# A change to a kernel

A Trainium2 kernel in Tile. Each change is traced through the code before it is run; then its result is given, and at the end why.

## The inputs

From the reference program:

~~~python
D_MODEL = 1024
BATCH = 1
SEQ = 1024
DEPTH = 1
N_Q_HEADS = 8
N_KV_HEADS = 2
HEAD_DIM = 64
WINDOW = 128
ATTN_BLOCK = WINDOW
ROPE_THETA = 10000.0
MLSTM_HEADS = 4
MLSTM_HEAD_DIM = 128
MLSTM_CHUNK = 64
CONV_WIDTH = 4
D_FF = -(-8 * D_MODEL // (3 * 256)) * 256
NORM_EPS = 1e-6
ATTN_Q_WIDTH = N_Q_HEADS * HEAD_DIM
ATTN_KV_WIDTH = N_KV_HEADS * HEAD_DIM
MLSTM_WIDTH = MLSTM_HEADS * MLSTM_HEAD_DIM
IN_SPLIT_SIZES = (ATTN_Q_WIDTH, ATTN_KV_WIDTH, ATTN_KV_WIDTH,
                  MLSTM_WIDTH, MLSTM_WIDTH, MLSTM_WIDTH, MLSTM_WIDTH,
                  MLSTM_HEADS, MLSTM_HEADS, D_MODEL, D_MODEL)
IN_WIDTH = sum(IN_SPLIT_SIZES)
RET_HEADS = 8
DSA_HEADS = 8
RET_WIDTH = RET_HEADS * HEAD_DIM
DSA_WIDTH = DSA_HEADS * HEAD_DIM
MIX_WIDTH = RET_WIDTH + DSA_WIDTH
IDX_HEADS = 8
IDX_DIM = 64
TOPK_MAX = 256
RET_CHUNK = 128
Q_BLOCK = 128
D_FF_2 = 2816
CONV_WIDTH_2 = 3
EPS = 1e-6
_drawn_inputs = setup_inputs
def setup_inputs(seed=0):
    out = dict(first_inputs(seed))
    for name, value in second_inputs(seed + 1).items():
        if name != "x":
            out[name + "_2"] = value
    return out
def setup_inputs(seed=0):
    import zlib
    import numpy as np
    out = dict(_drawn_inputs(seed))
    spreads = {}
    factors = {'conv_b': 8.0,
     'attn_sinks': 7.722,
     'mix_norm_post_2': 4.027,
     'ffn_norm_pre_2': 3.753,
     'ffn_norm_post_2': 5.511,
     'conv_b_2': 7.57}
    for name, (base, spread) in spreads.items():
        noise = np.random.default_rng([zlib.crc32(name.encode()), seed]).standard_normal(out[name].shape)
        drawn = base * np.exp(spread * noise) if base else spread * noise
        out[name] = __import__('jax').numpy.asarray(drawn.astype(out[name].dtype))
    for name, factor in factors.items():
        out[name] = (out[name] * factor).astype(out[name].dtype)
    return out
~~~

## The kernel

This version passes the check below. Parts that the changes do not touch are left out, as marked.

~~~python
import itertools
import math
from contextlib import ExitStack
import numpy as np
import concourse.bass as bass
from concourse import mybir
F32 = mybir.dt.float32
F32R = mybir.dt.float32r
BF16 = mybir.dt.bfloat16
I32 = mybir.dt.int32
AF = mybir.ActivationFunctionType
ALU = mybir.AluOpType
AX = mybir.AxisListType
P = 128
S = 1024
D = 1024
NT = S // P
KT = D // P
NF = 22
EPS = 1e-6
HALF = 512
# ... lines 22 to 29 left out
KAPPA = 0.25 / math.sqrt(128.0)
# ... lines 31 to 37 left out
_rest = 2 * math.pi
for _i in range(5):
    _p = math.floor(_rest * 2.0 ** (5 + 8 * _i)) / 2.0 ** (5 + 8 * _i) if _i < 4 else float(np.float32(_rest))
    TWO_PI.append(_p)
# ... lines 42 to 47 left out
class Steps:
    def __init__(self):
        self.now, self.due, self.quota = 0, {}, 0.0
    def at(self, lag, fn, early=False):
        self.due.setdefault((self.now + lag, early), []).append(fn)
    def run(self, early=False):
        for fn in self.due.pop((self.now, early), []):
            fn()
class Builder:
    def __init__(self, tc, I, out, dbg=None):
        self.tc, self.nc, self.I, self.out, self.dbg = tc, tc.nc, I, out, dbg or {}
    def pool(self, es, name, bufs=1, space=None):
        kw = dict(name=name, bufs=bufs, reuse_waits="tile")
        if space is not None:
            kw["space"] = space
        return es.enter_context(self.tc.tile_pool(**kw))
    def setup(self, es):
        nc = self.nc
        self.big = self.pool(es, "big", 3)
        self.wp = self.pool(es, "wp")
        self.cp = self.pool(es, "cp")
        self.rows = self.pool(es, "rows", 3)
        self.psp = es.enter_context(self.tc.tile_pool(name="psp", bufs=8, space=bass.MemoryType.PSUM))
        self.dram = es.enter_context(self.tc.tile_pool(name="dram", bufs=1, space=bass.MemoryType.DRAM))
        self.ident = self.cp.tile([P, P], F32, name="ident")
# ... lines 73 to 79 stand in the diff
        nc.sync.dma_start(self.ccol, self.I["c"])
        self.mhalf = self.cp.tile([P, 8], F32, name="mhalf")
        nc.vector.memset(self.mhalf, -0.5)
        self.zeros = self.cp.tile([P, 8], F32, name="zeros")
        nc.vector.memset(self.zeros, 0.0)
    def ps(self):
        return self.psp.tile([P, 512], F32, tag="pa", bufs=3, name="pa")
    def pd(self):
        return self.psp.tile([P, 512], F32, tag="pd", bufs=4, name="pd")
    def bigtile(self, shape, dt):
        return self.big.tile(shape, dt, tag="big", name="big")
    def mm3(self, ps, lh, ll, rh, rl, start, stop):
        mm = self.nc.tensor.matmul
        mm(ps, lh, rh, start=start, stop=False)
        mm(ps, lh, rl, start=False, stop=False)
        mm(ps, ll, rh, start=False, stop=stop)
    def row(self, src):
        t = self.rows.tile([P, D], F32, tag="row", name="row")
        self.nc.sync.dma_start(t, src.partition_broadcast(P))
        return t
    def rstd(self, pool, ssum, n, width, eps=EPS):
        nc = self.nc
        v = pool.tile([P, width], F32, tag="rs_v", bufs=8, name="rs_v")
        nc.vector.tensor_scalar(v, ssum, 1.0 / n, eps, op0=ALU.mult, op1=ALU.add)
# ... lines 104 to 127 stand in the diff
        W = {("o", i): w for i, w in enumerate(w0)}
        src = lambda kind, i: self.I["wu"][UNITS[names.get(kind, kind)] + i]
        grow, arow, shift = rows
# ... lines 131 to 136 stand in the diff
                slot()
                steps.run()
                steps.now += 1
        def load(tb, x):
            xin = pool.tile([P, D], F32, tag="xin", bufs=2, name="xin")
            nc.sync.dma_start(xin, x[tb * P : (tb + 1) * P, :])
            return xin
        def square(x, ss):
            junk = pool.tile([P, D], BF16, tag="junk", bufs=1, name="junk")
# ... lines 146 to 167 stand in the diff
            c = slice(u * 256, (u + 1) * 256)
            nc.vector.tensor_mul(mix[:, tb, c], ps[:, :256], grow[:, c])
# ... lines 170 to 184 stand in the diff
        for tb, ps in held.items():
            part(0, tb, ps)
        first = [tb for tb in (5, 6, 7, 0, 1, 2, 3, 4) if tb not in held] if held else list(range(NT))
# ... lines 188 to 194 stand in the diff
        hidden, acc = {}, []
        rows2 = rows2()
        def gate_up(f):
            w = W["gu", f]
            prev, pss, cs = [None, None], {}, {}
            def convolve(h, j, ps):
                col = j * NF + f
                wc = [self.cols[:, C_CONV2W + i * 2 * NF + col : C_CONV2W + i * 2 * NF + col + 1] for i in range(3)]
                bc = self.cols[:, C_CONV2B + col : C_CONV2B + col + 1]
                raw = pool.tile([P, 2 + HALF], F32, tag=f"raw{j}", bufs=2, name="craw")
                if h == 0:
                    nc.gpsimd.memset(raw[:, 0:2], 0.0)
                else:
                    nc.gpsimd.tensor_copy(raw[:, 0:2], prev[j][:, HALF : HALF + 2])
                prev[j] = raw
                nc.scalar.activation(raw[:, 2:], ps, AF.Copy)
                cv = cs[j] = pool.tile([P, HALF], F32, tag=f"cv{j}", bufs=2, name="cv")
                nc.scalar.activation(cv, ps, AF.Identity, scale=wc[2], bias=bc)
                nc.vector.scalar_tensor_tensor(cv, raw[:, 1 : 1 + HALF], wc[1], cv, op0=ALU.mult, op1=ALU.add)
                nc.vector.scalar_tensor_tensor(cv, raw[:, 0:HALF], wc[0], cv, op0=ALU.mult, op1=ALU.add)
            def product(h):
                if f not in hidden:
                    hidden[f] = hid_tile([P, 2, S])
                hi, lo = (hidden[f][:, i, h * HALF : (h + 1) * HALF] for i in range(2))
                g, u = (cs[0], cs[1]) if conv else (pss[0], pss[1])
                sg = pool.tile([P, HALF], F32, tag="sg", bufs=2, name="sg")
                nc.scalar.activation(sg, g, AF.Silu)
                nc.vector.tensor_mul(sg, sg, u)
                nc.scalar.activation(hi, sg, AF.Copy)
                nc.gpsimd.tensor_tensor(out=lo, in0=sg, in1=hi.bitcast(F32), op=ALU.subtract)
            def slot(h, j, half):
                if half == 0:
                    pss[j] = self.pd()
                for k in range(4 * half, 4 * half + 4):
                    c = slice(k * 256 + j * P, k * 256 + (j + 1) * P)
                    self.mm3(pss[j], w[0][:, c], w[1][:, c], mid[h][:, 0, k, :], mid[h][:, 1, k, :], k == 0, k == KT - 1)
                if half:
                    if conv:
                        convolve(h, j, pss[j])
                    if j:
                        product(h)
            return [lambda h=h, j=j, half=half: slot(h, j, half) for h in range(2) for j in range(2) for half in range(2)]
        def down(gs, tb, c):
            if not acc:
                acc.append(self.bigtile([P, NT, D], F32))
            ps = self.pd()
            fs = [2 * g + i for g in gs for i in range(2)]
            tok = slice(tb * P, (tb + 1) * P)
            for n, f in enumerate(fs):
                w = W["dn", f // 2]
                cw = slice(f % 2 * D + c * 512, f % 2 * D + (c + 1) * 512)
                self.mm3(ps, hidden[f][:, 0, tok], hidden[f][:, 1, tok], w[0][:, cw], w[1][:, cw], n == 0, n == len(fs) - 1)
            a = acc[0][:, tb, c * 512 : (c + 1) * 512]
            if gs[0] == 0:
                nc.vector.tensor_copy(a, ps)
            else:
                nc.vector.tensor_add(a, a, ps)
# ... lines 252 to 270 stand in the diff
        for g in range(G - 1 if ahead is None else G - 2):
            n = min(NF, 2 * g + 3)
# ... lines 273 to 324 stand in the diff
        lead = [lambda tb=tb: fn(tb, self.tok_major(nxt, tb, *W[unit], 256)) for tb in range(NT)]
        for i, tb in enumerate(range(n, NT)):
            slots += [lambda tb=tb: second(tb), lead[i]]
        slots += lead[NT - n :]
        k = NT - n + 2 * n
        at = {0: lambda: fetch("dn", G - 1, (1, 2, 2, 3)), 4: lambda: fetch(*unit, (k - 4, k - 4, k - 3, k - 3)),
              k + 3: lambda: fetch(*then, range(4, 8))}
        run([(lambda i=i, s=s: (at.get(i, int)(), s())) for i, s in enumerate(slots)])
        assert not steps.due
        return nxt, W[then]
    def column_sums(self, acc):
        pss = [self.pd() for _ in range(2)]
        for k in range(KT):
            self.nc.tensor.matmul(pss[k // 4][:, k % 4 * P : (k % 4 + 1) * P], acc[:, k * P : (k + 1) * P], self.ones, start=True, stop=True)
        return pss
    def ada_rest(self, j):
        nc = self.nc
        tile = lambda: self.rows.tile([P, D], F32, tag="row", name="row")
        g = (R_GPOSTM, None, R_GPREF, R_GPOSTF)[j]
        c0 = D * (2 + j)
        acc = tile()
        nc.gpsimd.memset(acc, 0.0)
        nc.sync.dma_start(acc[0:1, :], self.I["b_ada"][:, c0 : c0 + D])
        raws = []
        for k in range(KT + 1):
            if k < KT:
                raws.append(tile())
                nc.sync.dma_start(raws[k], self.I["w_ada"][k * P : (k + 1) * P, c0 : c0 + D])
# ... lines 353 to 369 stand in the diff
        nc, I = self.nc, self.I
        xt = self.bigtile([P, KT, S], F32)
        stg = [self.bigtile([P, 4, 2048], F32) for _ in range(2)]
        acc = pool.tile([P, 2048], F32, name="ada_acc")
        ss = pool.tile([P, NT], F32, name="n1_ss")
        eps = pool.tile([P, 1], F32, name="n1_eps")
        nc.gpsimd.memset(eps, EPS)
        nc.gpsimd.memset(acc, 0.0)
        xs = []
        ada = lambda k: nc.sync.dma_start(stg[k // 4][:, k % 4, :], I["w_ada"][k * P : (k + 1) * P, 0:2048])
        for tb in range(NT):
            xin = pool.tile([P, D], F32, tag="xin", bufs=6, name="xin")
            nc.sync.dma_start(xin, I["x"][tb * P : (tb + 1) * P, :])
            xs.append(xin)
            if tb == 5:
                self.load_rope(gp)
                nc.sync.dma_start(acc[0:1, :], I["b_ada"][:, 0:2048])
            if tb >= 5:
                ada(tb - 5)
        for k in range(3, KT):
            ada(k)
        def stat(tb):
            junk = pool.tile([P, D], BF16, tag="junk", bufs=1, name="junk")
            m = ss[:, tb : tb + 1]
            nc.scalar.activation(junk, xs[tb], AF.Square, scale=D ** -0.5, accum_out=m)
            nc.gpsimd.tensor_tensor(out=m, in0=m, in1=eps, op=ALU.add)
            nc.gpsimd.tensor_tensor(out=m, in0=m, in1=self.mhalf[:, 0:1], op=ALU.pow)
        def scale(tb):
            nc.scalar.activation(xs[tb], xs[tb], AF.Copy, scale=ss[:, tb : tb + 1])
        def turn(tb):
            for g in range(2):
                ps = self.ps()
                for k in range(4):
                    kt = g * 4 + k
                    nc.tensor.transpose(ps[:, k * P : (k + 1) * P], xs[tb][:, kt * P : (kt + 1) * P], self.ident)
                nc.scalar.activation(xt[:, g * 4 : g * 4 + 4, tb * P : (tb + 1) * P], ps.rearrange("p (k t) -> p k t", k=4), AF.Copy)
        pipeline(NT, [stat, scale, turn])
        rope_rest = self.rope_tables(pool)
        halves = [slice(0, D), slice(D, 2 * D)]
        for k in range(KT):
            for c in halves if k == KT - 1 else (slice(0, 2 * D),):
                nc.vector.scalar_tensor_tensor(acc[:, c], stg[k // 4][:, k % 4, c], self.ccol[:, k : k + 1], acc[:, c], op0=ALU.mult, op1=ALU.add)
        ab = gp.tile([P, 2, KT], F32, name="n1_ab")
        for i in range(2):
            pss = self.column_sums(acc[:, halves[i]])
            for q, ps in enumerate(pss):
                c = slice(q * 4, q * 4 + 4)
                src = ps.rearrange("p (k t) -> p k t", k=4)[:, :, 0]
                if i == 0:
                    nc.vector.tensor_copy(ab[:, 1, c], src)
                else:
                    nc.vector.scalar_tensor_tensor(ab[:, 0, c], src, 1.0, self.cols[:, C_GPREM + q * 4 : C_GPREM + q * 4 + 4], op0=ALU.add, op1=ALU.mult)
        rope_rest()
        return xt, ab
    def modulate(self, xt, ab, big, h, k):
        nc = self.nc
        src = xt[:, k, h * HALF : (h + 1) * HALF]
        a, b = ab[:, 0, k : k + 1], ab[:, 1, k : k + 1]
        nc.vector.tensor_scalar(src, src, a, b, op0=ALU.mult, op1=ALU.add)
        hi = big[:, 0, k, :]
        nc.scalar.activation(hi, src, AF.Copy)
        return lambda: nc.vector.tensor_tensor(out=big[:, 1, k, :], in0=src, in1=hi.bitcast(F32), op=ALU.subtract)
    def tok_major(self, bigs, tb, wh, wl, n):
        big, tok = bigs[tb // 4], slice(tb % 4 * P, (tb % 4 + 1) * P)
        ps = self.pd()
        for k in range(KT):
            w = slice(k * n, (k + 1) * n)
            self.mm3(ps[:, :n], big[:, 0, k, tok], big[:, 1, k, tok], wh[:, w], wl[:, w], k == 0, k == KT - 1)
        return ps
    def weights_later(self, steps, src, lags, n=2048, lo_engine=None, dst=None):
        nc = self.nc
        raw = self.wp.tile([P, n], F32, tag="raw", bufs=1, name="raw")
        nc.sync.dma_start(raw, src)
        w = []
        m = n // len(lags)
        def piece(i):
            if i == 0:
                for tag in ("whi", "wlo"):
                    w.append(dst([P, n]) if dst else self.wp.tile([P, n], F32R, tag=tag, bufs=2, name=tag))
            c = slice(i * m, (i + 1) * m)
            nc.scalar.activation(w[0][:, c], raw[:, c], AF.Copy)
            (lo_engine or nc.gpsimd).tensor_tensor(out=w[1][:, c], in0=raw[:, c], in1=w[0][:, c].bitcast(F32), op=ALU.subtract)
        for i, lag in enumerate(lags):
            steps.at(lag, lambda i=i: piece(i), early=True)
# ... lines 454 to 481 left out
        for h, dst in enumerate(dsts):
            nc.scalar.activation(
                dst[:, :, tb * P : (tb + 1) * P], ps[:, h * 256 : (h + 1) * 256].rearrange("p (v t) -> p v t", t=P), AF.Copy)
    def split_heads(self, src):
        nc = self.nc
        st = self.t2k("qs", F32R)
# ... lines 488 to 492 left out
    def stack_heads(self, st, dst, dve=False):
        nc = self.nc
        ps = self.ps()
# ... lines 496 to 506 left out
    def rope_tables(self, tmp):
# ... lines 508 to 515 left out
        for scale in (4096.0, 1.0):
# ... lines 517 to 520 left out
        cs = self.rows.tile([P, 2, NT, 64], F32, tag="row", name="cs1")
# ... lines 522 to 536 left out
    def swa_keys(self, steps, kt, va, gates):
        nc = self.nc
        def project(tb, ps):
# ... lines 540 to 542 left out
            st = self.t2k("ks", F32R)
# ... lines 544 to 546 left out
    def swa_unit(self, steps, g, kt, va):
        nc = self.nc
        sink, nsink = self.sinks[:, g * 4 : (g + 1) * 4], self.nsinks[:, g * 4 : (g + 1) * 4]
        def project(tb, ps):
# ... lines 551 to 556 left out
            def turn():
                it["qt"] = self.t2k("qt", F32R)
                self.stack_heads(it["q"], it["qt"])
# ... lines 560 to 582 left out
            def scale():
                den = it["den"]
                nc.vector.reciprocal(den, den)
                for a in range(2):
                    s = it["s"][a][:, : 2 * n].rearrange("p (j t) -> p j t", j=2)
                    nc.gpsimd.tensor_tensor(out=s, in0=s, in1=den[:, 2 * a : 2 * a + 2, None].to_broadcast([P, 2, n]), op=ALU.mult)
# ... lines 589 to 607 left out
            def finish():
                yt = self.t1k("yt")
                nc.scalar.activation(yt, it["y"][:, :256], AF.Copy)
                nc.sync.dma_start(self.ya[:, 2 * g : 2 * g + 2, tb * P : (tb + 1) * P], yt.rearrange("p (j t) -> p j t", j=2))
# ... lines 612 to 619 left out
    def mlstm_gates(self, gates, pool):
        nc = self.nc
        H = 4
        rows = self.bigtile([P, 8, S], F32)
        ig, f, e, b, m, t5 = (rows[0:H, i, :] for i in range(6))
        for kind, dst in enumerate((ig, f)):
# ... lines 626 to 632 left out
        nc.scalar.activation(e, e, AF.Exp, scale=-1.0)
# ... lines 634 to 639 left out
        nc.scalar.activation(e, e, AF.Ln, bias=1.0)
# ... lines 641 to 675 left out
        for c in range(2):
# ... lines 677 to 679 left out
            src = ps.rearrange("p (t k r) -> p t k r", t=4, k=4)
# ... lines 681 to 683 left out
        ps = self.ps()
# ... lines 685 to 688 left out
    def mlstm_units(self, pool, p):
        nc = self.nc
        big = self.bigtile([P, 8 * S], F32)
# ... lines 692 to 694 left out
        def conv(w, j, h, ps):
# ... lines 696 to 711 left out
        st = {"qk": qk, "tho": tho}
        def values(tb, ps):
            if tb == 0:
                st["v1"] = pool().tile([P, NT, 2, 130], F32, tag="v1", bufs=1, name="v1")
# ... lines 716 to 720 left out
    def mlstm_pair(self, steps, pool, p, st):
# ... lines 722 to 724 left out
        sts, kws, nums, ys = {}, {}, {}, {}
# ... lines 726 to 794 left out
        def finish(h, c):
            num, (mv, fac) = nums[h], ys[h]
            if c == 0:
                ys[h, "p"] = [self.ps(), self.ps()]
            pys = ys[h, "p"]
            y = self.t1k("lny")
            for j in range(2):
                nc.vector.tensor_scalar(y[:, j * P : (j + 1) * P], num[:, c, j, 0:128], mv[:, c, j, 0:1], fac[:, c, j : j + 1],
                                        op0=ALU.subtract, op1=ALU.mult)
            nc.vector.scalar_tensor_tensor(y, tho[:, h * 4 + c, :], 1.0, y, op0=ALU.add, op1=ALU.mult)
            def turn():
                for j in range(2):
                    nc.tensor.transpose(pys[j][:, c * P : (c + 1) * P], y[:, j * P : (j + 1) * P], self.ident)
                if c == 3:
                    for j in range(2):
                        yt = self.t2k("lnt")
                        hd = 2 * p + j
                        nc.vector.tensor_scalar(yt, pys[j], self.cols[:, C_NORMW + hd : C_NORMW + hd + 1], 0.5, op0=ALU.mult, op1=ALU.mult)
                        nc.sync.dma_start(self.ym[:, hd, h * HALF : (h + 1) * HALF], yt)
            steps.at(1, turn)
# ... lines 815 to 825 left out
        self.nc.scalar.activation(tg, ps, AF.Tanh, scale=0.5)
# ... lines 827 to 829 left out
        raw = self.rows.tile([P, S], F32, tag="row", name="yraw")
# ... lines 831 to 833 left out
    def merge_unit(self, steps, out, u):
        nc = self.nc
        ts = {}
        def fetch(j, h):
            f, tok = 2 * u + j, slice(h * HALF, (h + 1) * HALF)
            ts[j, h] = []
            for b in range(2):
                tg = self.mx.tile([P, HALF], F32, tag=f"mtg{b}", bufs=3 - b, name="mtg")
                nc.sync.dma_start(tg, (self.tga, self.tgm)[b][:, f, tok])
                ts[j, h].append(tg)
# ... lines 844 to 862 left out
    def block1_mixer(self):
# ... lines 864 to 870 left out
        steps = Steps()
        seq = [("qa", 0), ("qa", 1)]
# ... lines 873 to 886 left out
        with ExitStack() as es:
# ... lines 888 to 923 left out
                    pss = [self.pd() if h == 0 else self.psp.tile([P, 512], F32, tag="py", bufs=1, name="py") if q == 3 else self.ps() for q in range(4)]
# ... lines 925 to 935 left out
            for i, (name, u) in enumerate(seq):
# ... lines 937 to 964 left out
                else:
                    if name[:4] == "pair":
                        fn, pace = (lambda j, h, ps: conv(u, j, h, ps)), 0.38
                    else:
# ... lines 969 to 979 left out
                        fn, pace = (lambda j, h, ps: self.branch_gate((self.tga, self.tgm)[p], u, j, h, ps)), 0.38
# ... lines 981 to 1004 left out
    def load_block1_consts(self, pool):
        nc, I = self.nc, self.I
# ... lines 1007 to 1026 left out
    def load_block2_consts(self, pool):
        nc, I = self.nc, self.I
# ... lines 1029 to 1037 left out
    def index_unit(self, steps, kit):
        nc = self.nc
        def project(tb, ps):
# ... lines 1041 to 1044 left out
            st = self.t2k("ks", F32R)
# ... lines 1046 to 1048 left out
    def index_scores(self, steps, u, kit, qring, isc):
        nc = self.nc
        def project(tb, ps):
# ... lines 1052 to 1055 left out
            def scores(h):
                hd = 4 * u + h
                rl = self.rows.tile([P, S], F32, tag="row", name="rl")
# ... lines 1059 to 1063 left out
                sg = self.wsgn[:, tb, hd : hd + 1]
# ... lines 1065 to 1076 left out
    def top_k(self, isc):
# ... lines 1078 to 1087 left out
        for i, tb in enumerate(tbs):
# ... lines 1089 to 1126 left out
        lo, hi, up = (tile(k, I32) for k in ("lo", "hi", "up"))
        lo, hi, ua = lo[:, a0:], hi[:, a0:], up[:, a0:]
        nc.vector.tensor_scalar(lo, ta, 0xFFFF, None, op0=ALU.bitwise_and)
        nc.vector.tensor_scalar(lo, lo, 1.0, None, op0=ALU.add)
        nc.vector.tensor_scalar(hi, ta, 16, 0xFFFF, op0=ALU.logical_shift_right, op1=ALU.bitwise_and)
        nc.vector.tensor_scalar(ua, lo, 16, None, op0=ALU.logical_shift_right)
        nc.vector.tensor_tensor(out=hi, in0=hi, in1=ua, op=ALU.add)
        nc.vector.tensor_scalar(lo, lo, 0xFFFF, None, op0=ALU.bitwise_and)
        nc.vector.scalar_tensor_tensor(ua, hi, 16, lo, op0=ALU.logical_shift_left, op1=ALU.bitwise_or)
# ... lines 1136 to 1148 left out
        for i, tb in reversed(list(enumerate(tbs))):
# ... lines 1150 to 1152 left out
            eq = self.rows.tile([P, S], F32, tag="row", name="tk_eq")
            cum = self.rows.tile([P, S], F32, tag="row", name="tk_cum")
# ... lines 1155 to 1166 left out
    def retention_units(self, steps, g):
        nc = self.nc
        big = self.bigtile([P, 8 * S], F32)
# ... lines 1170 to 1176 left out
        def turn(v, dst, tb):
            ps = self.ps()
            for j in range(2):
                nc.tensor.transpose(ps[:, j * P : (j + 1) * P], v[:, j * P : (j + 1) * P], self.ident)
            nc.scalar.activation(dst[:, :, tb * P : (tb + 1) * P], ps[:, :256].rearrange("p (j t) -> p j t", j=2), AF.Copy)
# ... lines 1182 to 1192 left out
        def gates(tb, ps):
# ... lines 1194 to 1207 left out
            st = self.t2k("rst")
            steps.at(1, scores)
            steps.at(3, lambda: outputs(tb, gt, st.rearrange("p (j e c) -> p j e c", j=2, e=2)))
        def outputs(tb, gt, st):
# ... lines 1212 to 1214 left out
            for j in range(2):
                if tb:
                    nc.tensor.matmul(po[:, j * P : (j + 1) * P], qT[:, j, tok], R[:, j * P : (j + 1) * P], start=True, stop=False, skip_group_check=True)
                for e in range(2):
                    c0 = j * P + e * 64
                    nc.tensor.matmul(po[:, c0 : c0 + 64], st[:, j, e, :], rv[:, tb, c0 : c0 + 64], start=tb == 0, stop=True, skip_group_check=True)
            if tb < NT - 1:
# ... lines 1222 to 1226 left out
                gv = gtab.rearrange("p j d -> p (j d)")
# ... lines 1228 to 1237 left out
            ss = self.mx.tile([P, 4], F32, tag="rss", bufs=2, name="rss")
# ... lines 1239 to 1247 left out
        def finish(tb, o):
            ps = self.ps()
            for j in range(2):
                nc.tensor.transpose(ps[:, j * P : (j + 1) * P], o[:, j * P : (j + 1) * P], self.ident)
            yt = self.t1k("ryt")
            nc.scalar.activation(yt, ps[:, :256], AF.Copy)
            nc.sync.dma_start(self.ret[:, 2 * g : 2 * g + 2, tb * P : (tb + 1) * P], yt.rearrange("p (j t) -> p j t", j=2))
# ... lines 1255 to 1260 left out
    def sparse_load(self, steps, k, qts, lags, dve=False):
        res = {}
        def load(tb, qt, lags):
            q, st = [], {}
            def fetch():
                q.append(self.rows.tile([P, 512], F32, tag="row", name="daq"))
                self.nc.sync.dma_start(q[0], self.aq[tb * P : (tb + 1) * P, :])
            def split(c):
                st[c] = self.split_heads(q[0][:, c * 256 : (c + 1) * 256])
            steps.at(lags[0], fetch)
            for c in range(2):
                steps.at(lags[1 + 2 * c], lambda c=c: split(c))
                steps.at(lags[2 + 2 * c], lambda c=c: self.stack_heads(st[c], qt[:, c * 512 : (c + 1) * 512], dve))
        for i, tb in enumerate((NT - 1 - k, k)):
# ... lines 1275 to 1277 left out
    def sparse_pair(self, steps, k, qts, sring, pring, isc, out):
# ... lines 1279 to 1304 left out
        def scale(s, den):
            nc.vector.reciprocal(den, den)
            o = 0
            for i, tb in enumerate(tbs):
                n = (tb + 1) * P
                nc.gpsimd.tensor_tensor(out=s[:, o : o + n], in0=s[:, o : o + n], in1=den[:, i : i + 1].to_broadcast([P, n]), op=ALU.mult)
                o += n
        def turn(h, s):
            pt = pts[h] = next(pring)
            for c, c0 in enumerate(range(0, NT + 1, 4)):
                m = min(4, NT + 1 - c0)
                ps = self.ps()
                for b in range(m):
                    nc.tensor.transpose(ps[:, b * P : (b + 1) * P], s[:, (c0 + b) * P : (c0 + b + 1) * P], self.ident)
                dst = pt[:, c0 * P : (c0 + m) * P]
                if c == 1:
                    nc.vector.tensor_copy(dst, ps[:, : m * P])
                else:
                    nc.scalar.activation(dst, ps[:, : m * P], AF.Copy)
# ... lines 1324 to 1326 left out
                    pos[tb] = self.psp.tile([P, 512], F32, tag="py", bufs=1, name="py") if tb == tbs[0] else self.pd()
# ... lines 1328 to 1337 left out
        def finish(tb):
            src = pos[tb].rearrange("p (k t) -> p k t", k=4)
            tok = slice(tb % 4 * P, (tb % 4 + 1) * P)
            hi = out[tb // 4][:, 0, 4:8, tok]
            nc.scalar.activation(hi, src, AF.Copy)
            nc.vector.tensor_sub(out[tb // 4][:, 1, 4:8, tok], src, hi.bitcast(F32))
        return head
    def block2_mixer(self, bigs, w):
# ... lines 1346 to 1348 left out
        with ExitStack() as es:
# ... lines 1350 to 1373 left out
            units = [("kx", 0), ("iq", 0), ("iq", 1), ("aq", 1)] + [(n, g) for g in range(2) for n in ("rq", "rk", "rv", "rg")]
            ret = None
            quota = 0
            for i, (name, g) in enumerate(units):
                tbs = range(2 if name == "iq" else 0, NT)
                m = len(tbs)
                if name == "kx":
                    fn = self.index_unit(steps, kit)
                elif name == "iq":
                    fn = self.index_scores(steps, g, kit, qring, isc)
                elif name == "aq":
                    fn = self.sparse_queries(g)
                else:
                    if name == "rq":
                        ret = self.retention_units(steps, g)
                    fn = ret[name]
                nxt = units[i + 1] if i + 1 < len(units) else ("wout2", 0)
                w2 = self.weights_later(steps, wu(*nxt), range(m - 4, m))
                for tb in tbs:
                    if name == "aq" and tb == 3:
                        topk = self.top_k(isc)
                    if (name, g) == ("rg", 1) and tb == 2:
                        out = [self.bigtile([P, 2, KT, HALF], F32R)]
                        load = lambda k, lags: self.sparse_load(steps, k, [out[k // 2][:, i, k % 2 * 2 : k % 2 * 2 + 2, :] for i in range(2)], lags, k > 0)
                        qts = load(0, ((1, 2, 4, 3, 5), (2, 3, 5, 5, 7)))
                    steps.run(early=True)
# ... lines 1400 to 1404 left out
                    fn(tb, self.tok_major(bigs, tb, *w, 256))
                    steps.run()
# ... lines 1407 to 1412 left out
            out.append(self.bigtile([P, 2, KT, HALF], F32R))
            def ret_part(i, eng):
                h, kt = divmod(i, 4)
                raw = self.rows.tile([P, HALF], F32, tag="row", name="rraw")
                nc.sync.dma_start(raw, self.ret[:, kt, h * HALF : (h + 1) * HALF])
                hi = out[h][:, 0, kt, :]
                nc.scalar.activation(hi, raw, AF.Copy)
                eng.tensor_tensor(out=out[h][:, 1, kt, :], in0=raw, in1=hi.bitcast(F32), op=ALU.subtract)
            for k in range(NT // 2):
                head = self.sparse_pair(steps, k, qts, sring, pring, isc, out)
                for h in range(8):
                    if h == 0 and k < NT // 2 - 1:
                        nxt = load(k + 1, ((0, 1, 3, 5, 7), (3, 4, 6, 8, 10)))
                    if (k, h) == (0, 2):
                        w2 = self.weights_later(steps, wu("wout2", 1), range(4, 8))
                    steps.run(early=True)
                    head(h)
                    steps.run()
# ... lines 1431 to 1433 left out
                qts = nxt
# ... lines 1435 to 1437 left out
            while steps.due:
                steps.run(early=True)
                if len(held) < 3:
                    held[len(held)] = self.tok_major(out, len(held), *w, 256)
                steps.run()
                steps.now += 1
        return out, held, (w, w2)
    def run(self):
        I = self.I
        vec = lambda i: self.row(I["rowvecs"][i : i + 1, :])
        mod = lambda i: self.row(self.modrow[i : i + 1, :])
        with ExitStack() as es:
            self.setup(es)
            x1 = self.dram.tile([S, D], F32, name="x1_d")
            x2 = self.dram.tile([S, D], F32, name="x2_d")
            x3 = self.dram.tile([S, D], F32, name="x3_d")
            self.aq = self.dram.tile([S, 512], F32, name="aq_d")
            ET = mybir.EngineType
            es.enter_context(self.tc.manual_schedule(engines={ET.PE, ET.DVE, ET.Activation, ET.Pool}))
            bigs, w0 = self.block1_mixer()
            with ExitStack() as es2:
                pool = self.pool(es2, "of1")
                def queries(tb, ps):
                    if tb == 0:
                        self.mx, self.rings = pool, (6, 0)
                        cs = self.rows.tile([P, 2, NT, 64], F32, tag="row", name="cs2")
# ... lines 1464 to 1470 stand in the diff
                pool = self.pool(es2, "of2")
                self.dense(pool, bigs, held, w0, {"o": "wout2", "gu": "gu2", "dn": "dn2"}, x2, x3, self.out,
                           (vec(R_MPOST2), vec(R_FPRE2), None), lambda: (vec(R_FPOST2), None), True)
INV_FREQ = (np.float64(10000.0) ** (-np.arange(32) / 32.0)).astype(np.float32)
def _unit(w, cols):
    w = w[:, cols]
    return np.ascontiguousarray(w.reshape(-1, P, w.shape[1]).transpose(1, 0, 2)).reshape(P, -1)
def _pairs(w, n, width=256):
    return [_unit(w, slice(i * width, (i + 1) * width)) for i in range(n)]
def _gate_up(g, u):
    return [_unit(np.concatenate([g[:, i * P : (i + 1) * P], u[:, i * P : (i + 1) * P]], 1), slice(None)) for i in range(NF)]
def _down(w):
    return [_unit(w[i * 256 : (i + 1) * 256], slice(None)) for i in range(NF // 2)]
def _unit_table():
    t, n = {}, 0
    for name, count in (("qa", 2), ("pair0", 4), ("pair1", 4), ("ga", 4), ("gm", 4), ("br", 4), ("wout", 4), ("gu", NF),
                        ("dn", NF // 2), ("kx", 1), ("iq", 2), ("aq", 2), ("rq", 2), ("rk", 2), ("rv", 2), ("rg", 2),
# ... lines 1488 to 1491 left out
UNITS = _unit_table()
def host_arrays(inp):
# ... lines 1494 to 1496 left out
    def add(name, units):
        assert UNITS[name] == sum(len(g) for g in groups)
        groups.append(units)
    w = a["w_in"][0]
    add("qa", _pairs(w[:, 0:512], 2))
    for p in range(2):
        add(f"pair{p}", [_unit(w, slice(768 + j * 512 + p * 256, 768 + j * 512 + (p + 1) * 256)) for j in range(4)])
# ... lines 1504 to 1506 left out
    add("br", [np.concatenate([x, y], 1) for x, y in zip(_pairs(wa, 4), _pairs(wm, 4))])
    add("wout", _pairs(a["w_out"][0], 4))
    add("gu", _gate_up(a["w_ffn_gate"][0], a["w_ffn_up"][0]))
    add("dn", _down(a["w_ffn_down"][0]))
    w2 = a["w_in_2"][0]
    kx = np.concatenate([w2[:, 3200:3264], w2[:, 2560:2624], w2[:, 3264:3272], w2[:, 2624:2688], np.zeros((D, 56), f)], 1)
    add("kx", [_unit(kx, slice(None))])
    add("iq", _pairs(w2[:, 2688:3200], 2))
    add("aq", _pairs(w2[:, 2048:2560], 2))
    for j, n in enumerate(("rq", "rk", "rv", "rg")):
# ... lines 1517 to 1523 left out
    o["wu0"] = _unit(np.concatenate([w[:, 512:768], w[:, 2816:2824]], 1), slice(None))
    o["x"] = a["x"][0]
    o["rowvecs"] = np.concatenate(
        [a["b_ada"][0].reshape(6, D)]
# ... lines 1528 to 1532 left out
    o["c"] = np.ascontiguousarray(a["c"][0].reshape(KT, P).T)
# ... lines 1534 to 1544 left out
    o["ident"] = np.eye(P, dtype=f)
# ... lines 1546 to 1574 left out
~~~

## The check

Each version is built for the chip and then run in the instruction-level simulator with its race detector on. The run must end, and the outputs must be finite and agree with the reference within bounds. A version can fail by a data race, a semaphore race, a deadlock, NaN or inf, wrong values, a read of memory that it has not written, or a refusal by the build. The simulator fills memory that was never written with NaN and refuses most reads of bytes that still belong to an earlier tile. Tile gives a tile its slot at its first write; tiles of one tag take their slots in the order in which the code first writes them, while other ready work may be reordered; a deadlock over slots is found when the kernel is built.

## Change 1, to the kernel above

~~~diff
--- before.py
+++ after.py
@@ -73,7 +73,6 @@
         nc.sync.dma_start(self.ident, self.I["ident"])
         self.cols = self.cp.tile([P, NCOLS], F32, name="cols")
         nc.sync.dma_start(self.cols, self.I["cols"])
-        self.shift_f = self.cp.tile([P, KT], F32, name="shift_f")
         self.ones = self.cp.tile([P, P], F32, name="ones")
         nc.vector.memset(self.ones, 1.0)
         self.ccol = self.cp.tile([P, KT], F32, name="ccol")
@@ -104,24 +103,16 @@
         r = pool.tile([P, width], F32, tag="rs_r", bufs=8, name="rs_r")
         nc.gpsimd.tensor_tensor(out=r, in0=v, in1=self.mhalf[:, :width], op=ALU.pow)
         return r
-    def transpose_split(self, x, c0, tbl, big, kt0, nkt, shift=None):
+    def transpose_split(self, x, tbl, big, kt0, nkt):
         nc = self.nc
         for g in range(0, nkt, 4):
-            n = min(4, nkt - g)
             ps = self.ps()
-            for k in range(n):
-                nc.tensor.transpose(ps[:, k * P : (k + 1) * P], x[:, c0 + (g + k) * P : c0 + (g + k + 1) * P], self.ident)
-            src = ps[:, : n * P].rearrange("p (k t) -> p k t", k=n)
-            hi = big[:, 0, kt0 + g : kt0 + g + n, tbl * P : (tbl + 1) * P]
-            lo = big[:, 1, kt0 + g : kt0 + g + n, tbl * P : (tbl + 1) * P]
-            if shift is None:
-                nc.scalar.activation(hi, src, AF.Copy)
-                nc.vector.tensor_sub(lo, src, hi.bitcast(F32))
-            else:
-                for k in range(n):
-                    col = shift[:, kt0 + g + k : kt0 + g + k + 1]
-                    nc.scalar.activation(hi[:, k], src[:, k], AF.Identity, bias=col)
-                    nc.vector.scalar_tensor_tensor(lo[:, k], src[:, k], col, hi[:, k].bitcast(F32), op0=ALU.add, op1=ALU.subtract)
+            for k in range(4):
+                nc.tensor.transpose(ps[:, k * P : (k + 1) * P], x[:, (g + k) * P : (g + k + 1) * P], self.ident)
+            src = ps.rearrange("p (k t) -> p k t", k=4)
+            hi, lo = (big[:, i, kt0 + g : kt0 + g + 4, tbl * P : (tbl + 1) * P] for i in range(2))
+            nc.scalar.activation(hi, src, AF.Copy)
+            nc.vector.tensor_sub(lo, src, hi.bitcast(F32))
     def dense(self, pool, bigs, held, w0, names, x_src, x_mid, x_dst, rows, rows2, conv, ahead=None):
         nc = self.nc
         steps = Steps()
@@ -131,6 +122,8 @@
         mid, nxt = [], []
         def fetch(kind, i, lags, **kw):
             W[kind, i] = self.weights_later(steps, src(kind, i), lags, **kw)
+        def after(lag, fn):
+            steps.at(math.ceil(lag), fn, early=lag != int(lag))
         def run(slots):
             for slot in slots:
                 steps.run(early=True)
@@ -146,22 +139,26 @@
             nc.scalar.activation(junk[:, : x.shape[1]], x, AF.Square, accum_out=ss)
         def column(tag, width=1):
             return pool.tile([P, width], F32, tag=tag, bufs=8, name=tag)
-        def residual(tb, y, r, xin, dst, nrow):
+        def residual(tb, y, r, xin, dst, row, shift, lags):
             ss = column("ss")
             def add():
-                nc.vector.scalar_tensor_tensor(xin, y, r, xin, op0=ALU.mult, op1=ALU.add)
-                nc.sync.dma_start(dst[tb * P : (tb + 1) * P, :], xin)
-                if nrow is not None:
-                    square(xin, ss)
-                    steps.at(0, scale)
-            def scale():
-                r2 = self.rstd(pool, ss, D, 1)
-                steps.at(1, lambda: nc.vector.scalar_tensor_tensor(y, xin, r2, nrow, op0=ALU.mult, op1=ALU.mult), early=True)
-            steps.at(1, add, early=True)
-        def turn(x, tb, dst, shift=None):
+                x = xin()
+                nc.vector.scalar_tensor_tensor(x, y, r, x, op0=ALU.mult, op1=ALU.add)
+                nc.sync.dma_start(dst[tb * P : (tb + 1) * P, :], x)
+                if row is not None:
+                    square(x, ss)
+                    after(lags[1], lambda: scale(x, self.rstd(pool, ss, D, 1)))
+            def scale(x, r2):
+                def apply():
+                    nc.vector.scalar_tensor_tensor(y, x, r2, row, op0=ALU.mult, op1=ALU.mult)
+                    if shift is not None:
+                        nc.gpsimd.tensor_tensor(out=y, in0=y, in1=shift, op=ALU.add)
+                after(lags[2], apply)
+            after(lags[0], add)
+        def turn(x, tb, dst):
             if tb % 4 == 0:
                 dst.append(self.bigtile([P, 2, KT, HALF], F32R))
-            self.transpose_split(x[:, tb, :], 0, tb % 4, dst[-1], 0, KT, shift)
+            self.transpose_split(x[:, tb, :], tb % 4, dst[-1], 0, KT)
         mix = self.bigtile([P, NT, D], F32)
         sss = pool.tile([P, NT, 4], F32, name="mss")
         def part(u, tb, ps):
@@ -170,15 +167,18 @@
             square(ps[:, :256], sss[:, tb, u : u + 1])
         def proj(u, tb):
             def slot():
-                xin = load(tb, x_src) if u == 3 else None
                 part(u, tb, self.tok_major(bigs, tb, *W["o", u], 256))
                 if u == 3:
+                    xin = load(tb, x_src)
                     ss = column("ss")
                     nc.vector.reduce_sum(ss, sss[:, tb, :], axis=AX.X)
-                    residual(tb, mix[:, tb, :], self.rstd(pool, ss, D, 1), xin, x_mid, arow)
-                    if tb % 4 == 3:
+                    residual(tb, mix[:, tb, :], self.rstd(pool, ss, D, 1), lambda: xin, x_mid, arow, shift, (1, 1, 0.5))
+                    if tb == 3:
                         for i in range(4):
-                            steps.at(i + 1, lambda t=tb - 3 + i: turn(mix, t, mid, shift), early=True)
+                            after(2 * i + 0.5, lambda t=i: turn(mix, t, mid))
+                    if tb == 7:
+                        for i in range(4):
+                            after((i if shift is None else 2 * i) + 0.5, lambda t=4 + i: turn(mix, t, mid))
             return slot
         def hid_tile(shape):
             return pool.tile(shape, F32R, tag="hid", bufs=3 if conv else 4, name="hid")
@@ -188,7 +188,7 @@
         slots = [(0, tb) for tb in first] + [(1, tb) for tb in range(NT)]
         slots += [(2, 0), (2, 1), (3, 0), (3, 1)] + [(u, tb) for tb in range(2, NT) for u in (2, 3)]
         calls = {(1, 0): lambda: fetch("o", 2, (1, 2, 3, 4)), (1, 5): lambda: fetch("o", 3, (3, 3, 4, 4)),
-                 (3, 1): lambda: fetch("gu", 0, (4, 5, 6, 7), dst=hid_tile)}
+                 (3, 1): lambda: fetch("gu", 0, (4, 5, 6, 7), dst=hid_tile), (2, 6): lambda: fetch("gu", 1, (4, 5, 6, 7))}
         if ("o", 1) not in W:
             calls[0, 0] = lambda: fetch("o", 1, range(4, 8))
         run([(lambda s=s: (calls.get(s, int)(), proj(*s)())) for s in slots])
@@ -252,19 +252,20 @@
         def both(gs, tb):
             for c in range(2):
                 down(gs, tb, c)
-        def finish(tb, xin, nrow):
+        def finish(tb, xin, row):
             a = acc[0][:, tb, :]
             ss = column("ss")
             square(a, ss)
-            r = self.rstd(pool, ss, D, 1)
-            nc.gpsimd.tensor_tensor(out=a, in0=a, in1=rows2[0], op=ALU.mult)
-            residual(tb, a, r, xin, x_dst, nrow)
-        def units(seq, after):
+            def scale():
+                r = self.rstd(pool, ss, D, 1)
+                nc.gpsimd.tensor_tensor(out=a, in0=a, in1=rows2[0], op=ALU.mult)
+                residual(tb, a, r, xin, x_dst, row, None, (1, 1, 1))
+            after(1, scale)
+        def units(seq, nxt_unit):
             for i, (kind, n) in enumerate(seq):
-                u = (seq + after)[i + 1 : i + 2]
                 slots = gate_up(n) if kind == "gu" else [lambda tb=tb: both((n,), tb) for tb in range(NT)]
-                if u:
-                    fetch(*u[0], range(4, 8))
+                if (kind, n) != ("gu", 0):
+                    fetch(*(seq + [nxt_unit])[i + 1], range(4, 8))
                 run(slots)
         seq, ready = [], 0
         G = NF // 2
@@ -273,52 +274,54 @@
             seq += [("gu", f) for f in range(ready, n)] + [("dn", g)]
             ready = n
         seq += [("gu", f) for f in range(ready, NF)]
-        units(seq, [("dn", G - 1 if ahead is None else G - 2)])
+        if not conv:
+            a, b = gate_up(0), gate_up(1)
+            run(a[:4] + b[:4] + a[4:])
+            fetch("gu", 2, range(4))
+            run(b[4:])
+            seq = seq[2:]
+        units(seq, ("dn", G - 1 if ahead is None else G - 2))
         if ahead is None:
             g = G - 1
             xs = self.bigtile([P, NT, D], F32)
             for tb in range(NT):
                 nc.sync.dma_start(xs[:, tb, :], x_mid[tb * P : (tb + 1) * P, :])
+            halves = [slice(c * 512, (c + 1) * 512) for c in range(2)]
+            ready = []
+            def store(tb, y, r, parts):
+                x = xs[:, tb, :]
+                for h in parts:
+                    nc.vector.scalar_tensor_tensor(x[:, h], y[:, h], r, x[:, h], op0=ALU.mult, op1=ALU.add)
+                    nc.sync.dma_start(x_dst[tb * P : (tb + 1) * P, h], x[:, h])
             def slot(tb):
-                both((g,), tb)
-                finish(tb, xs[:, tb, :], None)
-            def end():
-                tb = NT - 1
-                a, x = acc[0][:, tb, :], xs[:, tb, :]
-                ss = column("ss2", 2)
-                halves = [slice(c * 512, (c + 1) * 512) for c in range(2)]
-                ys = []
+                ss, st = column("ss2", 2), column("ss")
+                y = pool.tile([P, D], F32, tag="xin", bufs=2, name="yout")
                 for c, h in enumerate(halves):
                     down((g,), tb, c)
-                    square(a[:, h], ss[:, c : c + 1])
-                    y = pool.tile([P, HALF], F32, tag="sg", bufs=2, name="sg")
-                    nc.gpsimd.tensor_tensor(out=y, in0=a[:, h], in1=rows2[0][:, h], op=ALU.mult)
-                    ys.append(y)
-                st = column("ss")
+                    a = acc[0][:, tb, h]
+                    square(a, ss[:, c : c + 1])
+                    nc.gpsimd.tensor_tensor(out=y[:, h], in0=a, in1=rows2[0][:, h], op=ALU.mult)
+                if ready:
+                    store(*ready.pop(), [slice(0, D)])
                 nc.vector.tensor_add(st, ss[:, 0:1], ss[:, 1:2])
-                r = self.rstd(pool, st, D, 1)
-                for y, h in zip(ys, halves):
-                    nc.vector.scalar_tensor_tensor(x[:, h], y, r, x[:, h], op0=ALU.mult, op1=ALU.add)
-                    nc.sync.dma_start(x_dst[tb * P :, h], x[:, h])
-            run([lambda tb=tb: slot(tb) for tb in range(NT - 1)] + [end])
+                ready.append((tb, y, self.rstd(pool, st, D, 1)))
+            run([lambda tb=tb: slot(tb) for tb in range(NT)])
+            store(*ready.pop(), halves)
             return None, None
         g = (G - 2, G - 1)
         (unit, then), fn = ahead
+        def end(tb):
+            xin = []
+            steps.at(1, lambda: xin.append(load(tb, x_mid)), early=True)
+            finish(tb, lambda: xin[0], rows2[1])
+            after(5.5, lambda: turn(acc[0], tb, nxt))
         def merged(tb, c):
-            if c == 0:
-                xins[tb] = load(tb, x_mid)
             down(g, tb, c)
             if c:
-                finish(tb, xins[tb], rows2[1])
-                turn_later(tb)
+                end(tb)
         def second(tb):
-            xin = load(tb, x_mid)
             both(g[1:], tb)
-            finish(tb, xin, rows2[1])
-            turn_later(tb)
-        def turn_later(tb):
-            steps.at(5 if tb >= 5 else 4, lambda: turn(acc[0], tb, nxt), early=True)
-        xins = {}
+            end(tb)
         n = 5
         slots = [lambda tb=tb: both(g[:1], tb) for tb in range(n, NT)]
         slots += [lambda tb=tb, c=c: merged(tb, c) for tb in range(n) for c in range(2)]
@@ -353,17 +356,17 @@
             if k:
                 nc.vector.scalar_tensor_tensor(acc, raws[k - 1], self.ccol[:, k - 1 : k], acc, op0=ALU.mult, op1=ALU.add)
                 yield
-        if g is None:
-            for q, ps in enumerate(self.column_sums(acc)):
-                nc.scalar.activation(self.shift_f[:, q * 4 : q * 4 + 4], ps.rearrange("p (k t) -> p k t", k=4)[:, :, 0], AF.Copy)
-            return
-        gv = tile()
-        nc.sync.dma_start(gv[0:1, :], self.I["rowvecs"][g : g + 1, :])
+        if g is not None:
+            gv = tile()
+            nc.sync.dma_start(gv[0:1, :], self.I["rowvecs"][g : g + 1, :])
         for c in range(2):
             cs = slice(c * 512, (c + 1) * 512)
             ps = self.pd()
             nc.tensor.matmul(ps, self.ones, acc[:, cs], start=True, stop=True)
-            nc.vector.scalar_tensor_tensor(acc[0:1, cs], ps[0:1, :], 1.0 if j == 2 else 0.0, gv[0:1, cs], op0=ALU.add, op1=ALU.mult)
+            if g is None:
+                nc.vector.tensor_copy(acc[0:1, cs], ps[0:1, :])
+            else:
+                nc.vector.scalar_tensor_tensor(acc[0:1, cs], ps[0:1, :], 1.0 if j == 2 else 0.0, gv[0:1, cs], op0=ALU.add, op1=ALU.mult)
             yield
         nc.sync.dma_start(self.modrow[j : j + 1, :], acc[0:1, :])
     def first_norm(self, pool, gp):
@@ -1464,7 +1467,7 @@
                         self.nc.sync.dma_start(cs, I["cossin2"])
                         self.cos, self.sin = cs[:, 0], cs[:, 1]
                     self.sparse_queries(0)(tb, ps)
-                bigs, w0 = self.dense(pool, bigs, {}, w0, {"o": "wout", "gu": "gu", "dn": "dn"}, I["x"], x1, x2, (mod(0), mod(2), self.shift_f),
+                bigs, w0 = self.dense(pool, bigs, {}, w0, {"o": "wout", "gu": "gu", "dn": "dn"}, I["x"], x1, x2, (mod(0), mod(2), mod(1)),
                                       lambda: (mod(3), vec(R_MPRE2)), False, ((("aq", 0), ("kx", 0)), queries))
             bigs, held, w0 = self.block2_mixer(bigs, w0)
             with ExitStack() as es2:
~~~

### Trace

1. Hunks in order.
 - `setup`: `shift_f` is dropped.
 - `transpose_split`: `c0` and `shift` go; always four blocks per `ps`.
 - `dense`: adds `after`.
 - `residual`: takes `row, shift, lags`, and `xin` as a callable.
 - `proj`: `load` moves behind the matmuls; turns get new lags.
 - `calls`: `("gu", 1)` is fetched at `(2, 6)`.
 - `finish`, `units`: rstd one slot later; no fetch during `gu 0`.
 - Non-conv start is interleaved; the `ahead is None` tail is rewritten with `yout` under tag `xin`; `end(tb)` replaces `turn_later`.
 - `ada_rest`: for `g is None` it stores a row to `modrow[1]`.
 - `run`: `mod(1)` becomes the third `row` tile.

2. Does `modrow[1]` hold the right values? For j=1, `c0 = D * (2 + j)` is 3D, the columns that fed `shift_f`. `acc` holds b_ada in row 0 plus the c-weighted sums; the ones matmul adds over partitions into `ps`. `nc.vector.tensor_copy(acc[0:1, cs], ps[0:1, :])` is a VectorE PSUM read into SBUF fp32, legal. The second half uses other columns, so nothing is overwritten early. The final DMA writes `self.modrow[j : j + 1, :]`. Index 1 lies below the 3 that `mod(3)` already reads. The generator now yields twice more for j=1; its consumer stands in left-out lines, so whether it counts yields cannot be seen.

3. Is the new shift arithmetic equal to the old? Before, the column was added after the transpose, on both halves of the split. Now `out=y, in0=y, in1=shift` adds the broadcast row token-major, both operands [128, 1024] in SBUF. GpSimd may do that, as no PSUM is involved. The transpose and hi/lo split then see the shifted value. Same result.

4. `after`: 0.5 gives lag 1 early; 1 gives lag 1 late. Could a callback land in a list already popped? Every lag used is at least 1 after `ceil`, and `run` pops only the current slot. None is lost.

5. Projection by slot, with base b at `(2, 0)`: u=3 for tb 0..7 falls at b+2, 3, 5, 7, 9, 11, 13, 15. With `(1, 1, 0.5)`, add is at s+1 late, scale at s+2 late, apply at s+3 early: b+5, 6, 8, 10, 12, 14, 16, 18. Turns from tb=3 (b+7), at ceilings 1, 3, 5, 7, are at b+8, 10, 12, 14. The applies for tb 0..3 ended by b+10, and each turn follows its own. From tb=7 with shift: b+16, 18, 20, 22 against applies 12, 14, 16, 18. With `shift is None`: b+16, 17, 18, 19 against the same; the tightest, tb=7, turns at 19 after 18. No turn reads an unnormalised row.

6. `xin` has two slots. Load tb=2 at b+5 needs tb=0's apply at b+5 early, which is before it; tb=3 at b+7 needs b+6; tb=4 at b+9 needs b+8. Clear.

7. `big` has three slots: `bigs[0]`, `bigs[1]`, `mix`. `mid[0]` is first written at b+8, after `bigs[0]` was last read at (3,3), b+7. `mid[1]` is at b+16, after b+15. `acc` comes with the first `down`, after the last turn of `mix` at b+22. No circle.

8. The first gate/up units. The non-conv run begins at b+16: `a[:4]` 16..19, `b[:4]` 20..23, `a[4:]` 24..27. h=1 reads `mid[1]`, whose last turn is b+22. Conv reaches h=1 at b+20, after b+19. Both hold.

9. Weights. `gu 0` is fetched at b+3, with pieces b+7..10 in two `hid` slots. `gu 1` is fetched at b+12, pieces b+16..19: the single `raw` is free, and `whi`/`wlo` reuse o2's slot, last read by (2,7) at b+14. `gate_up(1)` finds `W["gu", 1]` set. `fetch("gu", 2, range(4))` runs before `run(b[4:])`, so lag 0 early is executed in its first slot, and the four slots finish the pieces before `gu 2`. `seq = seq[2:]` keeps gu2 onward, and its first unit fetches dn0. In conv, `gu 1` then fetches gu2, as needed.

10. Is `hid` short in the interleave? Non-conv has four: gu0 hi, gu0 lo, hidden[0], hidden[1]. hidden[2] is written during gu2, after `a[4:]` ended the gu0 weights. Exactly enough. Conv has three and does not interleave: two weights plus hidden[0], then hidden[1].

11. `row` has three slots, all taken by `mod(0), mod(2), mod(1)`. `rows2()` asks for two more before tb=7's apply at b+18 is issued. Can that circle? The first gets grow's slot (last read b+15). The second waits for arow, released by that apply, which needs `x`, `r2` and `shift` only. `rows2[1]` is first read in the `ahead` phase. `cs2` takes the third slot after shift's last read. The wait resolves.

12. `ahead` phase: `end` falls at slots 4, 6, 8, 10, 12 (merged), then 13, 15, 17. Load is at e+1 early, scale e+1 late, add e+2 late, so `xin[0]` exists. Apply is e+4 late, turn e+6 early. Turns: 10, 12, 14, 16, 18, 19, 21, 23. Leads: 14, 16, 18, 19, 20, 21, 22, 23. lead[7] at 23 follows its turn in 23 early. With ends 12 and 13 only one apart, the load at 14 early wants the slot of end 10, released by apply at 14 late. That apply does not need this load, whose first reader is the add at 15 late: a delay, not a cycle. The last slot is 23, so `assert not steps.due` holds.

13. Final tail: `yout` in two slots; y for tb=2 reuses tb=0's, read by `store` in slot 1. `ready` is rebound to a list only after its integer use. `ss2` columns 0 and 1 are both written by `square` before `tensor_add`. The last `store` uses `halves`, earlier ones the whole row; all 8 blocks are written.

14. Remaining operands: `tensor_sub` takes one PSUM input, within the one-PSUM-input rule that the Trainium skill's PSUM page gives for VectorE. `residual` no longer uses old names, and the only printed `transpose_split` call has the new signature.

15. Weighing: no fault was found. The riskiest new access is the read of `modrow[1]` as a broadcast row, closed by `nc.sync.dma_start(self.modrow[j : j + 1, :], acc[0:1, :])` now being reached for j=1; the unseen consumer of the two added yields is the remaining doubt. Next in risk is the tight `row` ring, which step 11 resolves. The forecast is a pass.

Verdict before the run: it passes the check (chance of passing: 84 in 100).

### Result

The version passed the check.

## Why change 1 passed

A near version deadlocked:

~~~text
DeadlockException: Deadlock detected!
Tile row_7571 (needed by I-7572, InstDMACopy from kernel.py::97) is waiting for a slot of tag 'row' (without tag= or offset=, a tile's tag is its name) of pool 'rows' (bufs=3); all of that tag's slots are held by row_6426, row_6428, row_6430.
Tile xin_7114 (needed by I-7115, InstDMACopy from kernel.py::135) is waiting for a slot of tag 'xin' (without tag= or offset=, a tile's tag is its name) of pool 'of1' (bufs=2); all of that tag's slots are held by xin_7002, xin_7041.
[cut]
~~~

From that version to this one (the hunks that bear on the fault; one other is left out):

~~~diff
--- before.py
+++ after.py
@@ -173,5 +173,5 @@
                     ss = column("ss")
                     nc.vector.reduce_sum(ss, sss[:, tb, :], axis=AX.X)
-                    residual(tb, mix[:, tb, :], self.rstd(pool, ss, D, 1), lambda: xin, x_mid, arow, shift, (1, 2, 2.5))
+                    residual(tb, mix[:, tb, :], self.rstd(pool, ss, D, 1), lambda: xin, x_mid, arow, shift, (1, 1, 0.5))
                     if tb == 3:
                         for i in range(4):
~~~

The version is most breakable at the two-slot `xin` ring of the projection phase. Count slots from b, where `(2, 0)` runs. `xin = load(tb, x_src)` runs at b+5 for tb=2 and reuses the slot of tb=0, which is free only after the apply of tb=0 has read x.

With `(1, 1, 0.5)`, add runs at s+1 late, scale at s+2 late and apply at s+3 early. The apply of tb=0 therefore falls at b+5 early, ahead of the add of tb=2 at b+6 late on the manually ordered VectorE stream. In the steady part the apply of tb-2 falls at s-1, the add of tb at s+1.

With the near version's `(1, 2, 2.5)`, apply falls at s+6. The apply of tb=0 then stands at b+8, behind the add of tb=2. That add needs the load, the load needs the slot, and the slot needs that apply.

The message prints this wait: `xin_7114`, with `xin_7002` and `xin_7041` holding both slots, likely tb=2, 0 and 1. `row_7571` is likely a consequence: the three older row tiles are read by work behind the blocked add. The build finds this cycle, so no program reaches a chip. The rule comes from the code and the message.

The trace in hindsight. The forecast was right. Step 6 decided it: it set tb=2's load at b+5 against the apply of tb=0 at b+5 early, which is the place where the near version broke. It stopped short of naming the add on VectorE that would close the cycle. Step 11's release of arow's slot rests on the same lags. Step 15 ranked `modrow[1]` and the row ring as the risks, ahead of the xin ring. Step 2 left the consumer of the two added yields open, since it stands in left-out lines; the pass settles that doubt for the simulator.

To carry over. When lags of deferred steps change under a tile ring of n buffers, check that the last reader of tile t-n is issued on its in-order engine before the first instruction that needs tile t.
